# A change to a kernel

A Trainium2 kernel in Tile. Each change is traced through the code before it is run; then its result is given, and at the end why.

## The inputs

From the reference program:

~~~python
D_MODEL = 1024
BATCH = 1
SEQ = 256
DEPTH = 1
MIX_WIDTH = D_MODEL
SGU_GROUPS = 4
SGU_CH = D_MODEL // 8
SGU_WIDTH = SGU_GROUPS * SGU_CH
CHUNK = 128
DIFF_HEADS = 4
DIFF_QK_DIM = D_MODEL // 16
DIFF_V_DIM = 2 * DIFF_QK_DIM
DIFF_QK_WIDTH = DIFF_HEADS * 2 * DIFF_QK_DIM
DIFF_WIDTH = DIFF_HEADS * DIFF_V_DIM
Q_BLOCK = 128
IN_WIDTH = 2 * SGU_WIDTH + 2 * DIFF_QK_WIDTH + DIFF_WIDTH
MEM_LEN = 256
MEM_HEADS = 4
MEM_HEAD_DIM = D_MODEL // MEM_HEADS
MEM_WIDTH = MEM_HEADS * MEM_HEAD_DIM
N_GROUPS = 4
EXPERTS_PER_GROUP = 8
N_EXPERTS = N_GROUPS * EXPERTS_PER_GROUP
TOP_K = 2
D_EXPERT = D_MODEL // 2
EXPERT_BLOCK = 128
RMS_EPS = 1e-6
LN_EPS = 1e-5
N_MIXERS = 2
ATT_HEADS = 8
ATT_HEAD_DIM = D_MODEL // ATT_HEADS
MOBA_BLOCK = 256
MOBA_TOPK = 3
MOBA_QUERY_CHUNK = 32
MLSTM_HEADS = 8
MLSTM_DV = D_MODEL // MLSTM_HEADS
MLSTM_DQK = MLSTM_DV // 2
MLSTM_CHUNK = 64
GATE_SOFTCAP = 15.0
D_FF = 4 * D_MODEL
N_ATTN_LAYERS = (DEPTH + N_MIXERS - 1) // N_MIXERS
def setup_inputs(seed=0):
    out = dict(first_inputs(seed))
    for name, value in second_inputs(seed + 1).items():
        if name != "x":
            out[name + "_2"] = value
    return out
def setup_inputs(seed=0):
    import zlib
    import numpy as np
    out = dict(_drawn_inputs(seed))
    spreads = {}
    factors = {'sgu_ln_b': 3.914,
     'lambda_k1': 4.558,
     'lambda_q2': 4.616,
     'norm_xq': 2.844,
     'norm_mem': 3.618,
     'b_router_group': 50.016,
     'b_router_expert': 30.916,
     'norm_ffn': 3.055}
    for name, (base, spread) in spreads.items():
        noise = np.random.default_rng([zlib.crc32(name.encode()), seed]).standard_normal(out[name].shape)
        drawn = base * np.exp(spread * noise) if base else spread * noise
        out[name] = __import__('jax').numpy.asarray(drawn.astype(out[name].dtype))
    for name, factor in factors.items():
        out[name] = (out[name] * factor).astype(out[name].dtype)
    return out
~~~

## The kernel

This version passes the check below. Parts that the changes do not touch are left out, as marked.

~~~python
from contextlib import ExitStack
import concourse.bass as bass
import concourse.tile as tile
from concourse import mybir
from concourse._compat import with_exitstack
from concourse.bass import ds
F32 = mybir.dt.float32
F32R = mybir.dt.float32r
BF = mybir.dt.bfloat16
I32 = mybir.dt.int32
U32 = mybir.dt.uint32
AF = mybir.ActivationFunctionType
OP = mybir.AluOpType
AX = mybir.AxisListType
NEG = -1.0e30
RMS_EPS = 1e-6
LN_EPS = 1e-5
MAGIC = float(0x5F3759DF)
LAMBDA_INIT = 0.8 - 0.6
CAP = 64
NE = 32
STRIDE = 256
RAW = 6
RAW2 = 2
SPL = 6
POOLQ = (1,)
LEAD, S0, S1, S2, S3 = 5, 2, 3, 3, 4
UNITS = (0, 1, 4, 5, 6, 7, 2, 3)
class K:
    def __init__(self, tc, I, out):
        self.tc = tc
        self.nc = tc.nc
        self.I = I
        self.out = out
        self.raw2 = None
        self.turn = 0
    def raw_tile(self):
        t = self.turn % (RAW + RAW2)
        self.turn += 1
        pool = self.raw if self.raw2 is None or t < RAW else self.raw2
        return pool.tile([128, 2048], F32, name="raw")
# ... lines 42 to 44 left out
def rsqrt(k, v, n, scale=None):
    nc = k.nc
    seed = small(k, n, "rqi", dt=I32)
    nc.vector.tensor_scalar(seed, v.bitcast(I32), -0.5, MAGIC, op0=OP.mult, op1=OP.add)
    r0 = seed.bitcast(F32)
    y, w, u = small(k, n, "rqy"), small(k, n, "rqw"), small(k, n, "rqu")
    r = small(k, n, "rqr", 6)
    if n == 1:
        nc.vector.scalar_tensor_tensor(y, r0, v, r0, op0=OP.mult, op1=OP.mult)
        nc.vector.tensor_scalar(w, y, -1.0, None, op0=OP.add)
        nc.vector.tensor_scalar(u, y, C4, C3 - C4, op0=OP.mult, op1=OP.add)
        t = small(k, 1, "rqt")
        nc.vector.tensor_scalar(t, u, w, C2, op0=OP.mult, op1=OP.add)
        rw = small(k, 1, "rqx")
        if scale is not None:
            rs = small(k, 1, "rqs")
            nc.vector.tensor_mul(rs, r0, scale)
            r0 = rs
        nc.vector.tensor_mul(rw, r0, w)
        t2 = small(k, 1, "rqt")
        nc.vector.tensor_scalar(t2, t, w, C1, op0=OP.mult, op1=OP.add)
        nc.vector.tensor_scalar(r, t2, rw, r0, op0=OP.mult, op1=OP.add)
        return r
    nc.vector.tensor_mul(y, r0, r0)
    nc.vector.tensor_mul(y, y, v)
    nc.vector.tensor_scalar(w, y, -1.0, None, op0=OP.add)
    nc.vector.tensor_scalar(u, w, C4, C3, op0=OP.mult, op1=OP.add)
    nc.vector.tensor_mul(u, u, w)
    nc.vector.scalar_tensor_tensor(u, u, C2, w, op0=OP.add, op1=OP.mult)
    nc.vector.scalar_tensor_tensor(u, u, C1, w, op0=OP.add, op1=OP.mult)
    nc.vector.scalar_tensor_tensor(r, u, 1.0, r0, op0=OP.add, op1=OP.mult)
    return r
class Chunk:
# ... lines 78 to 103 stand in the diff
        hi, lo = self.parts[u // 2]
        s = slice((u % 2) * 512, (u % 2) * 512 + 512)
        return hi[:, s], lo[:, s]
def cols(w, c0):
    return w[:, c0:c0 + 512].rearrange("(kt p) n -> p kt n", p=128)
def rows(w, r0):
    return w[r0:r0 + 512, :].rearrange("(ft p) n -> p ft n", p=128)
def tok(tb):
    return slice(tb * 128, tb * 128 + 128)
def half(n):
    return slice(n * 512, n * 512 + 512)
def mm3(nc, out, lhs, rhs, start, stop):
    (lh, ll), (rh, rl) = lhs, rhs
    nc.tensor.matmul(out, lh, rh, start=start, stop=False, skip_group_check=True)
    nc.tensor.matmul(out, lh, rl, start=False, stop=False, skip_group_check=True)
    nc.tensor.matmul(out, ll, rh, start=False, stop=stop, skip_group_check=True)
def token_major(k, xT, chunk, in_turn=False):
    xh, xl = xT
    ps = [k.acc.tile([128, 512], F32, name="acc") for _ in range(2)]
    order = [(kt, tb) for kt in UNITS for tb in range(2)]
    if in_turn:
        order.sort(key=lambda o: o[1])
    for kt, tb in order:
        t = tok(tb)
        mm3(k.nc, ps[tb], (xh[:, kt, t], xl[:, kt, t]), chunk.unit(kt), kt == UNITS[0], kt == UNITS[-1])
    return ps
def feature_major(k, xT, chunk, pool):
    xh, xl = xT
    for pair in range(2):
        ps = pool.tile([128, 2, 256], F32, name="acc" if pool is k.acc else "wk")
        for r in range(2):
            f = tok(2 * pair + r)
            for kt in UNITS:
                wh, wl = chunk.unit(kt)
                mm3(k.nc, ps[:, r], (wh[:, f], wl[:, f]), (xh[:, kt], xl[:, kt]),
                    kt == UNITS[0], kt == UNITS[-1])
        yield pair, ps
def load_gain(k, name):
    gb = k.pa.tile([128, 1024], F32, name="gb", bufs=2)
    src = k.I[name]
    k.nc.gpsimd.dma_start(gb, bcast_rows(src, 1024))
    return gb
def small(k, n, name, bufs=4, dt=F32):
    return k.sm.tile([128, n], dt, name=name if n <= 2 else name + "8", bufs=bufs if n <= 2 else 2)
def mean_sq(k, src, junk=None):
    m = small(k, 1, "ms", 8)
    if junk is None:
        junk = k.wk.tile([128, 512], F32, name="wk")
    k.nc.scalar.activation(junk, src, AF.Square, scale=1.0 / 32, accum_out=m)
    return m
def rms(k, parts):
    v = small(k, 1, "rv")
    if len(parts) == 1:
        k.nc.vector.tensor_scalar(v, parts[0], RMS_EPS, None, op0=OP.add)
    else:
        k.nc.vector.tensor_scalar(v, parts[0], parts[1], RMS_EPS, op0=OP.add, op1=OP.add)
    return rsqrt(k, v, 1)
def diagonal(k, r):
    diag = k.pa.tile([128, 128], F32, name="diag", bufs=2)
    k.nc.vector.tensor_scalar(diag, k.ident, r, None, op0=OP.mult)
    return diag
def split_T(k, y, xT, tb, r=None, halves=(0, 1)):
    nc = k.nc
    xh, xl = xT
    diag = k.ident if r is None else diagonal(k, r)
    for q in halves:
        ps = k.wk.tile([128, 4, 128], F32, name="wk")
        for j in range(4):
            nc.tensor.matmul(ps[:, j], y[:, tok(4 * q + j)], diag, start=True, stop=True)
        d = (slice(None), slice(4 * q, 4 * q + 4), tok(tb))
        nc.scalar.activation(xh[d], ps, AF.Copy)
        nc.vector.tensor_sub(xl[d], ps, xh[d].bitcast(F32))
def new_T(k):
    xh = k.pa.tile([128, 8, 256], F32R, name="hTh", bufs=2)
    xl = k.pa.tile([128, 8, 256], F32R, name="hTl", bufs=2)
    return xh, xl
def project_add(k, xT, w, gb, perm=False):
    nc, x = k.nc, k.x
    y = k.pa.tile([128, 2, 1024], F32, name="big8", bufs=1)
    parts = [[], []]
    for n in range(2):
        c = Chunk(k, cols(w, n * 512))
        for tb, ps in enumerate(token_major(k, xT, c, in_turn=(n == 1))):
            xs = x[:, tb, half(n)]
            nc.vector.tensor_add(xs, xs, ps)
            parts[tb].append(mean_sq(k, xs))
            gs = gb[:, half(n)]
            ys = y[:, tb, half(n)]
            if perm:
                ys = y[:, tb].rearrange("t (kt p) -> t p kt", kt=8)[:, n * 64:n * 64 + 64]
                xs, gs = (v.rearrange("t (p kt) -> t p kt", kt=8) for v in (xs, gs))
            nc.vector.tensor_mul(ys, xs, gs)
    return y, parts
def setup(k, const):
    nc, I = k.nc, k.I
    x = const.tile([128, 2, 1024], F32, name="x")
    for tb in range(2):
        nc.sync.dma_start(x[:, tb], I["x"][0, tok(tb), :])
    k.x = x
    ident = const.tile([128, 128], F32, name="ident")
    nc.gpsimd.memset(ident, 1.0)
    nc.gpsimd.affine_select(ident, ident, pattern=[[-1, 128]], compare_op=OP.is_equal, fill=0.0,
                            base=0, channel_multiplier=1)
    k.ident = ident
    di = k.pa.tile([128, 384], I32, name="gb", bufs=2)
# ... lines 209 to 216 left out
def softmax_parts(k, s, n, p):
    nc = k.nc
    nm = small(k, n, "nm")
    nc.vector.tensor_reduce(nm, s, axis=AX.X, op=OP.max, negate=True)
    sm = small(k, n, "sme")
    for i in range(n):
        nc.scalar.activation(p[:, i], s[:, i], AF.Exp, bias=nm[:, i:i + 1],
                             accum_out=sm[:, i:i + 1])
# ... lines 225 to 227 left out
def first_mixers(k):
    nc, tc, I = k.nc, k.tc, k.I
    x = k.x
    with ExitStack() as ctx:
# ... lines 232 to 237 left out
        hT = new_T(k)
        y = k.pa.tile([128, 2, 1024], F32, name="big8", bufs=1)
        gmix = k.pa.tile([128, 1024], F32, name="gb", bufs=2)
        nc.sync.dma_start(gmix, bcast_rows(I["norm_mix"], 1024))
        for tb in range(2):
            parts = [mean_sq(k, x[:, tb, half(n)]) for n in range(2)]
# ... lines 244 to 247 left out
        for tb, ps in enumerate(token_major(k, hT, c)):
# ... lines 249 to 251 left out
        for j, ps in feature_major(k, hT, c, k.acc):
            nc.scalar.activation(qT[:, 2 * j:2 * j + 2], ps, AF.Copy, scale=64 ** -0.5)
        gmem = k.pa.tile([128, 1024], F32, name="gb", bufs=2)
        nc.sync.dma_start(gmem, bcast_rows(I["norm_mem"], 1024))
        mem = k.pa.tile([128, 2, 1024], F32, name="big8", bufs=1)
# ... lines 257 to 272 left out
        for j, ps in feature_major(k, hT, c, k.acc):
# ... lines 274 to 277 left out
        nc.vector.tensor_reduce(ls, lt, axis=AX.X, op=OP.add)
# ... lines 279 to 285 left out
        for tb in range(2):
            parts = [mean_sq(k, mem[:, tb, half(n)]) for n in range(2)]
# ... lines 288 to 296 left out
                sp = k.wk.tile([128, 384], F32, name="wk")
# ... lines 298 to 309 left out
        po = []
        def diff_values(h):
            if not po:
                po.extend(k.acc.tile([128, 4, 128], F32, name="acc") for _ in range(2))
            p = S[h][:, 0]
            pt = k.wk.tile([128, 384], F32, name="wk")
# ... lines 316 to 326 left out
        for tb, ps in enumerate(token_major(k, hT, c)):
# ... lines 328 to 341 left out
        for tb in range(2):
# ... lines 343 to 347 left out
        for j, ps in feature_major(k, hT, c, k.acc):
# ... lines 349 to 362 left out
        for j, _ in enumerate(mem_k(0)):
# ... lines 364 to 377 left out
        pw = k.wk.tile([128, 512], F32, name="wk")
# ... lines 379 to 382 left out
        for tb in range(2):
            t = tok(tb)
            sp = k.wk.tile([128, 4, 128], F32, name="wk")
# ... lines 386 to 392 left out
        for _ in mem_k(1):
            pass
        for qb in range(2):
            o = os[qb]
            nc.vector.tensor_mul(o, o, ro[:, qb * 4:qb * 4 + 4, None].to_broadcast([128, 4, 128]))
            pt = k.wk.tile([128, 4, 128], F32, name="wk")
            for h in range(4):
                nc.tensor.transpose(pt[:, h], o[:, h], k.ident)
            t = tok(qb)
            nc.scalar.activation(mh[:, 4:8, t], pt, AF.Copy, scale=subln)
            nc.vector.scalar_tensor_tensor(ml[:, 4:8, t], pt, subln, mh[:, 4:8, t].bitcast(F32),
                                           op0=OP.mult, op1=OP.subtract)
        def mem_v(n):
            c = Chunk(k, cols(wkv, 1024 + n * 512))
            t = a4([128, 2, 512])
            vm.append(t)
            for tb, ps in enumerate(token_major(k, mT, c)):
                nc.scalar.activation(t[:, tb], ps, AF.Copy)
        def mem_q(n, hq):
            c = Chunk(k, cols(I["w_q_mem"][0], n * 512))
            t = a4([128, 4, 256])
            qm.append(t)
            for j, ps in feature_major(k, hq, c, k.acc):
                nc.scalar.activation(t[:, 2 * j:2 * j + 2], ps, AF.Copy, scale=256 ** -0.5)
        y, parts = project_add(k, (mh, ml), I["w_out"][0], gxq)
        hq = new_T(k)
        for tb in range(2):
            split_T(k, y[:, tb], hq, tb, rms(k, parts[tb]))
# ... lines 421 to 423 left out
        def scores(h):
            for qb in range(2):
                sp = k.wk.tile([128, 1, 256], F32, name="wk")
                for d in range(2):
                    f = 2 * h + d
                    nc.tensor.matmul(sp[:, 0], qm[f // 4][:, f % 4, tok(qb)], kmT[f // 4][:, f % 4],
# ... lines 430 to 434 left out
        oT = []
        def attend(h):
            if not oT:
                oT.extend(new_T(k))
            oh, ol = oT
            pT = t2([128, 2, 256])
            for qb in range(2):
                pt = k.wk.tile([128, 2, 128], F32, name="wk")
                for mb in range(2):
                    nc.tensor.transpose(pt[:, mb], PR[h, qb][:, 0, tok(mb)], k.ident)
                nc.scalar.activation(pT[:, :, tok(qb)], pt, AF.Copy)
            po = k.wk.tile([128, 2, 256], F32, name="wk")
            for d in range(2):
                f = 2 * h + d
                for mb in range(2):
                    nc.tensor.matmul(po[:, d], vm[f // 4][:, mb, tok(f % 4)], pT[:, mb],
                                     start=(mb == 0), stop=(mb == 1))
            nc.scalar.activation(oh[:, 2 * h:2 * h + 2], po, AF.Copy)
            nc.vector.tensor_sub(ol[:, 2 * h:2 * h + 2], po, oh[:, 2 * h:2 * h + 2].bitcast(F32))
        scores(0)
        scores(1)
        attend(0)
        attend(1)
        mem_q(1, hq)
        scores(2)
        scores(3)
        mem_v(1)
        attend(2)
        attend(3)
    return tuple(oT)
def route_tables(k, R):
    nc, I = k.nc, k.I
    mp = rp = R.mp
    ii = rp.tile([128, 2, 64], I32, name="ii")
# ... lines 469 to 475 stand in the diff
    ri = rp.tile([128, NE], I32, name="ri")
    nc.gpsimd.iota(ri[0:64], pattern=[[STRIDE, NE]], base=0, channel_multiplier=1)
    nc.gpsimd.iota(ri[64:128], pattern=[[STRIDE, NE]], base=0, channel_multiplier=1)
    R.rowid = rowid = mp.tile([128, NE], F32, name="rowid")
    nc.vector.tensor_copy(rowid, ri)
    gi = rp.tile([128, 16], I32, name="gi")
    nc.gpsimd.iota(gi, pattern=[[2 * STRIDE, 16]], base=0, channel_multiplier=0)
    gbase = rp.tile([128, 16], F32, name="gbase")
    nc.vector.tensor_copy(gbase, gi)
    R.fold = fold = mp.tile([128, 64], F32, name="fold")
    nc.vector.tensor_copy(fold[0:64], k.ident[0:64, 0:64])
    nc.vector.tensor_copy(fold[64:128], k.ident[64:128, 64:128])
    tri = rp.tile([128, 128], BF, name="tri")
    nc.gpsimd.memset(tri, 1.0)
    nc.gpsimd.affine_select(tri, tri, pattern=[[1, 128]], compare_op=OP.is_gt, fill=0.0,
                            base=0, channel_multiplier=-1)
# ... lines 492 to 607 stand in the diff
                                           op0=OP.mult, op1=OP.add)
        ovs = rp.tile([128, 1], F32, name="ovs")
        nc.vector.tensor_reduce(ovs, ov, axis=AX.XY, op=OP.add)
        pf = k.wk.tile([1, 128], F32, name="wk")
        nc.tensor.transpose(pf, ovs, k.ident)
# ... lines 613 to 619 stand in the diff
    nc, tc, I = k.nc, k.tc, k.I
    x = k.x
    wg, wu, wd = I["w_gate"][0], I["w_up"][0], I["w_down"][0]
    R = Routing()
    with ExitStack() as ctx:
        R.mp = mp = ctx.enter_context(tc.tile_pool(name="moe", bufs=1))
        R.rp = mp
        R.P = mp.tile([128, 2, 256], F32, name="P")
        R.sidm = mp.tile([128, 2, 2, 16], F32, name="sidm")
        R.wc = mp.tile([128, NE], F32, name="wc")
        R.wov = mp.tile([128, 2, NE], F32, name="wov")
        R.flag = mp.tile([1, 1], I32, name="flag")
        k.raw2 = R.raw2 = ctx.enter_context(tc.tile_pool(name="raw2", bufs=RAW2))
# ... lines 633 to 640 stand in the diff
            else:
                src = wd[e].rearrange("(p ft) n -> p ft n", p=128)
            return Chunk(k, src, split=False)
# ... lines 644 to 658 stand in the diff
            for tb in range(2):
                s0, s1 = (R.sidm[:, tb, i, g:g + 1] if g else R.sid[:, tb, i:i + 1] for i in range(2))
                d0 = mp.tile([128, 128], F32, name="d0", bufs=2)
                if g == 0:
                    nc.vector.tensor_scalar(d0, R.iof, s0, None, op0=OP.is_equal)
                    nc.vector.scalar_tensor_tensor(D[:, tb], R.iof, s1, d0, op0=OP.is_equal, op1=OP.add)
                else:
                    d1 = mp.tile([128, 128], F32, name="d1", bufs=1)
                    nc.gpsimd.tensor_scalar(d0, R.iof, s0, None, op0=OP.is_equal)
                    nc.gpsimd.tensor_scalar(d1, R.iof, s1, None, op0=OP.is_equal)
                    nc.gpsimd.tensor_tensor(D[:, tb], d0, d1, op=OP.add)
            xg = k.pa.tile([128, 2, 8, 2, 64], F32R, name="hTh", bufs=2)
            XG[g] = xg, D
        def gather(g, q):
            xg, D = XG[g]
            ps = k.wk.tile([128, 4, 128], F32, name="wk")
            for j in range(4):
                for tb in range(2):
                    nc.tensor.matmul(ps[:, j], R.h[:, tb, tok(4 * q + j)], D[:, tb],
                                     start=(tb == 0), stop=(tb == 1))
            src = ps.rearrange("p kt (e s) -> p e kt s", e=2)
            hi, lo = (xg[:, :, 4 * q:4 * q + 4, i] for i in range(2))
            nc.scalar.activation(hi, src, AF.Copy)
            nc.vector.tensor_sub(lo, src, hi.bitcast(F32))
        def gu(e, chunk):
            ps = k.wk.tile([128, 512], F32, name="wk")
            xg = XG[e // 2][0]
            for kt in UNITS:
                st = xg[:, e % 2, kt].rearrange("p h s -> p (h s)")
                for i, w in enumerate(chunk.unit(kt)):
# ... lines 689 to 698 stand in the diff
                    for i, y in enumerate((yh, yl)):
                        nc.tensor.matmul(macc[tb][n], dt[:, tok(tb)], y[:, half(n)], start=False,
                                         stop=(e == NE - 1 and i == 1), skip_group_check=True)
        gsb = {}
        def gate(e):
            ps = gu(e, chunks.pop((e, 0)))
# ... lines 705 to 721 stand in the diff
                split(S0)
                u = mp.tile([128, 512], F32, name="usb", bufs=2)
                nc.vector.tensor_copy(u, ps)
                if pend is not None:
                    scatter(*pend)
                split(S1)
                pt = k.wk.tile([128, 2, 4, 64], F32, name="wk")
                for i, t in enumerate((gsb[e], u)):
                    for f in range(4):
                        nc.tensor.matmul(pt[:, i, f], t[:, f:512:4], R.fold, start=True, stop=True)
                sg = mp.tile([128, 4, 64], F32, name="sg", bufs=2)
                nc.scalar.activation(sg, pt[:, 0], AF.Silu)
                a = mp.tile([128, 4, 64], F32, name="a", bufs=2)
                nc.vector.tensor_mul(a, sg, pt[:, 1])
                ahl = mp.tile([128, 4, 2, 64], F32R, name="ahl", bufs=2)
                nc.vector.tensor_copy(ahl[:, :, 0], a)
                nc.vector.tensor_sub(ahl[:, :, 1], a, ahl[:, :, 0].bitcast(F32))
                g = e // 2 + 1
                if g < NE // 2:
                    gather(g, e % 2)
# ... lines 742 to 748 stand in the diff
                    f, n = divmod(u, 2)
                    st = ahl[:, f].rearrange("p a b -> p (a b)")
                    for i, w in enumerate(c.unit(u)):
                        nc.tensor.matmul(py[n], st, w, start=(u < 2 and i == 0),
                                         stop=(u in UNITS[-2:] and i == 1), skip_group_check=True)
                t0 = mp.tile([128, 2, 256], F32, name="t0", bufs=1)
                nc.gpsimd.tensor_scalar(t0, R.P, R.rowid[:, e:e + 1], None, op0=OP.is_equal)
                dt = mp.tile([128, 256], F32R, name="dt", bufs=2)
                nc.gpsimd.tensor_tensor(dt, t0[:, 0], t0[:, 1], op=OP.add)
                if e % 2 == 1 and g + 1 < NE // 2:
                    one_hots(g + 1)
                split(12 - S0 - S1 - S2 - S3)
                y8 = k.pa.tile([128, 2, 1024], F32R, name="hTl", bufs=2)
                yh, yl = y8[:, 0], y8[:, 1]
                for n in range(2):
                    s = half(n)
                    nc.scalar.activation(yh[:, s], py[n], AF.Copy, scale=R.wc[:, e:e + 1])
                    nc.vector.scalar_tensor_tensor(yl[:, s], py[n], R.wc[:, e:e + 1], yh[:, s].bitcast(F32),
                                                   op0=OP.mult, op1=OP.subtract)
                pend = (e, dt, yh, yl)
                if e == 0:
                    gf = load_gain(k, "norm_final")
                    g1 = load_gain(k, "norm_mix_pre_2")
                    nc.gpsimd.tensor_tensor(g1, g1, gf, op=OP.mult)
        scatter(*pend)
        k.raw2 = None
        wq = I["attn_w_qkv_2"][0]
        ahead = [Chunk(k, cols(wq, c0), split=(c0 == 0)) for c0 in (0, 1024, 2048)]
        spill(k, R, macc)
    return macc, gf, g1, ahead
def spill(k, R, macc):
    nc, tc, I = k.nc, k.tc, k.I
    n_over = nc.values_load(R.flag[0:1, 0:1], min_val=0, max_val=512)
    with tc.If(n_over > 0):
        hT = k.pa.tile([128, 8, 256], F32, name="hTl", bufs=2)
        for kt in range(8):
            ps = k.wk.tile([128, 256], F32, name="wk")
            for tb in range(2):
                nc.tensor.transpose(ps[:, tok(tb)], R.h[:, tb, tok(kt)], k.ident)
            nc.scalar.activation(hT[:, kt], ps, AF.Copy)
        with tc.For_i(0, NE, 1) as e:
            def half_load(name, j):
                w = R.raw2.tile([128, 2048], F32, name="raw")
                src = I[name][0][ds(e, 1)].rearrange("o (p a) n -> p (o a) n", p=128)
# ... lines 793 to 795 left out
            pg = [[k.wk.tile([128, 512], F32, name="wk") for _ in range(2)] for _ in range(2)]
            for i, name in enumerate(("w_gate", "w_up")):
                for j in range(2):
                    w = half_load(name, j)
                    for kt in range(4):
                        for tb in range(2):
                            nc.tensor.matmul(pg[tb][i], hT[:, 4 * j + kt, tok(tb)], w[:, half(kt)],
                                             start=(j == 0 and kt == 0), stop=(j == 1 and kt == 3))
            aT = []
            for tb in range(2):
                a = R.mp.tile([128, 512], F32, name="gsb", bufs=2)
                nc.scalar.activation(a, pg[tb][0], AF.Silu)
                nc.vector.tensor_mul(a, a, pg[tb][1])
                pt = k.wk.tile([128, 4, 128], F32, name="wk")
                for f in range(4):
                    nc.tensor.transpose(pt[:, f], a[:, f:512:4], k.ident)
                t = R.mp.tile([128, 4, 128], F32, name="usb", bufs=2)
                nc.scalar.activation(t, pt, AF.Copy)
                aT.append(t)
            py = [[k.wk.tile([128, 512], F32, name="wk") for _ in range(2)] for _ in range(2)]
# ... lines 816 to 843 left out
def second(k, macc, gf, gG, ahead):
    nc, tc, I = k.nc, k.tc, k.I
    x = k.x
    with ExitStack() as ctx:
        p3 = ctx.enter_context(tc.tile_pool(name="p3", bufs=1))
        def a4(shape, dt=F32):
            return p3.tile(shape, dt, name="a4", bufs=6)
        ones = p3.tile([128, 128], F32, name="ones")
        nc.gpsimd.memset(ones, 1.0)
        hT = new_T(k)
        y = k.pa.tile([128, 2, 1024], F32, name="big8", bufs=1)
        vs = p3.tile([128, 4], F32, name="vs")
        for tb in range(2):
# ... lines 857 to 860 left out
        for tb in range(2):
            px, py = [], []
            for n in range(2):
                xs, ys = x[:, tb, half(n)], y[:, tb, half(n)]
# ... lines 865 to 873 left out
        rb = p3.tile([128, 256], F32, name="rb")
        pr = k.wk.tile([128, 256], F32, name="wk")
        for tb in range(2):
            nc.tensor.matmul(pr[:, tok(tb)], ones, diagonal(k, r4[:, 2 + tb:3 + tb]), start=True, stop=True)
        nc.vector.tensor_copy(rb, pr)
        for tb in range(2):
# ... lines 880 to 883 left out
        oh, ol = new_T(k)
# ... lines 885 to 887 left out
        for hf in range(2):
# ... lines 889 to 900 left out
            for hh in range(4):
                h = 4 * hf + hh
                sp = k.wk.tile([128, 384], F32, name="wk")
# ... lines 904 to 907 left out
                pt = k.wk.tile([128, 384], F32, name="wk")
# ... lines 909 to 917 left out
                po = k.wk.tile([128, 256], F32, name="wk")
# ... lines 919 to 926 left out
        for tb in range(2):
            nc.gpsimd.tensor_tensor(xg[tb], x[:, tb], g2, op=OP.mult)
        nc.gpsimd.tensor_tensor(gmg, gm, g2, op=OP.mult)
        acc = [[], []]
        ug = k.pa.tile([128, 2, 1024], F32, name="big8", bufs=1)
        z = [a4([128, 1024]) for _ in range(2)]
        parts = [[], []]
# ... lines 934 to 939 left out
        hT = new_T(k)
        s2 = []
        for tb in range(2):
# ... lines 943 to 961 left out
        acc = [[k.acc.tile([128, 512], F32, name="acc") for _ in range(2)] for _ in range(2)]
# ... lines 963 to 974 left out
        def down(j, a):
            ah, al = a
            c = Chunk(k, rows(wd, j * 512))
            order = [(tb, u // 2, u % 2) for u in UNITS for tb in range(2)]
# ... lines 979 to 989 left out
        ug = k.pa.tile([128, 2, 1024], F32, name="big8", bufs=1)
        for tb in range(2):
# ... lines 992 to 994 left out
def model(ctx: ExitStack, tc: tile.TileContext, I, out):
    k = K(tc, I, out)
    const = ctx.enter_context(tc.tile_pool(name="const", bufs=1))
    k.sm = ctx.enter_context(tc.tile_pool(name="small", bufs=1))
    k.raw = ctx.enter_context(tc.tile_pool(name="rawp", bufs=RAW))
    k.whi = ctx.enter_context(tc.tile_pool(name="whip", bufs=SPL))
    k.wlo = ctx.enter_context(tc.tile_pool(name="wlop", bufs=SPL))
    k.pa = ctx.enter_context(tc.tile_pool(name="pa", bufs=1))
    k.acc = ctx.enter_context(tc.tile_pool(name="accp", bufs=4, space=bass.MemoryType.PSUM))
    k.wk = ctx.enter_context(tc.tile_pool(name="wkp", bufs=4, space=bass.MemoryType.PSUM))
    setup(k, const)
    oT = first_mixers(k)
# ... lines 1007 to 1031 left out
~~~

## The check

Each version is built for the chip and then run in the instruction-level simulator with its race detector on. The run must end, and the outputs must be finite and agree with the reference within bounds. A version can fail by a data race, a semaphore race, a deadlock, NaN or inf, wrong values, a read of memory that it has not written, or a refusal by the build. The simulator fills memory that was never written with NaN and refuses most reads of bytes that still belong to an earlier tile. Tile gives a tile its slot at its first write; tiles of one tag take their slots in the order in which the code first writes them, while other ready work may be reordered; a deadlock over slots is found when the kernel is built.

## Change 1, to the kernel above

~~~diff
--- before.py
+++ after.py
@@ -78,26 +78,29 @@
     def __init__(self, k, src, split=True):
         self.k = k
         a, n = src.shape[1:]
-        self.raw, self.parts = [], []
+        self.raw, self.his, self.parts = [], [], []
         for h in range(2):
             raw = k.raw_tile()
             k.nc.sync.dma_start(raw.rearrange("p (a n) -> p a n", n=n), src[:, h * a // 2:(h + 1) * a // 2])
             self.raw.append(raw)
         if split:
             self.split()
-    def split_one(self):
-        k, nc = self.k, self.k.nc
-        i = len(self.parts)
-        r = self.raw[i // 2][:, (i % 2) * 1024:(i % 2) * 1024 + 1024]
-        hi = k.whi.tile([128, 1024], F32R, name="whi")
-        nc.scalar.activation(hi, r, AF.Copy)
+    def quarter(self, i):
+        return self.raw[i // 2][:, (i % 2) * 1024:(i % 2) * 1024 + 1024]
+    def high(self):
+        hi = self.k.whi.tile([128, 1024], F32R, name="whi")
+        self.k.nc.scalar.activation(hi, self.quarter(len(self.his)), AF.Copy)
+        self.his.append(hi)
+        return len(self.his) == 4
+    def low(self):
+        k, i = self.k, len(self.parts)
         lo = k.wlo.tile([128, 1024], F32R, name="wlo")
-        eng = nc.gpsimd if i in POOLQ else nc.vector
-        eng.tensor_tensor(lo, r, hi.bitcast(F32), op=OP.subtract)
-        self.parts.append((hi, lo))
+        eng = k.nc.gpsimd if i in POOLQ else k.nc.vector
+        eng.tensor_tensor(lo, self.quarter(i), self.his[i].bitcast(F32), op=OP.subtract)
+        self.parts.append((self.his[i], lo))
         return i == 3
     def split(self):
-        while not self.split_one():
+        while not (self.high(), self.low())[1]:
             pass
         return self
     def unit(self, u):
@@ -469,7 +472,7 @@
     nc.gpsimd.iota(ii, pattern=[[STRIDE, 2], [1, 64]], base=0, channel_multiplier=0)
     R.iof = iof = mp.tile([128, 128], F32, name="iof")
     nc.vector.tensor_copy(iof, ii.rearrange("p a b -> p (a b)"))
-    im = rp.tile([128, 2, 64], I32, name="im")
+    im = rp.tile([128, 2, 64], I32, name="ii")
     nc.gpsimd.iota(im, pattern=[[0, 2], [1, 64]], base=0, channel_multiplier=0)
     imod = rp.tile([128, 128], F32, name="imod")
     nc.vector.tensor_copy(imod, im.rearrange("p a b -> p (a b)"))
@@ -492,116 +495,142 @@
     ones = rp.tile([128, 128], BF, name="ones")
     nc.gpsimd.memset(ones, 1.0)
     wr = rp.tile([128, 8, 36], F32, name="wr")
-    nc.gpsimd.dma_start(wr[:, :, 0:4], I["w_router_group"][0].rearrange("(p kt) n -> p kt n", p=128))
-    nc.gpsimd.dma_start(wr[:, :, 4:36], I["w_router_expert"][0].rearrange("(p kt) n -> p kt n", p=128))
+    nc.gpsimd.dma_start(wr[:, :, 0:4], I["w_router_group"][0].rearrange("(kt p) n -> p kt n", p=128))
+    nc.gpsimd.dma_start(wr[:, :, 4:36], I["w_router_expert"][0].rearrange("(kt p) n -> p kt n", p=128))
+    gc = rp.tile([128, 8], F32, name="gc")
+    nc.gpsimd.dma_start(gc, I["norm_ffn"].rearrange("o (kt p) -> p (o kt)", p=128))
+    nc.vector.tensor_mul(wr, wr, gc[:, :, None].to_broadcast([128, 8, 36]))
     rb = rp.tile([128, 36], F32, name="rb")
     nc.gpsimd.dma_start(rb[:, 0:4], bcast_rows(I["b_router_group"], 4))
     nc.gpsimd.dma_start(rb[:, 4:36], bcast_rows(I["b_router_expert"], 32))
     R.tables = imod, gbase, tri, ones, wr, rb
-def route(k, R, y, parts):
-    nc, x = k.nc, k.x
-    mp = rp = R.mp
-    imod, gbase, tri, ones, wr, rb = R.tables
-    hT = k.pa.tile([128, 8, 256], F32, name="hTl", bufs=2)
-    gp = rp.tile([128, 2, 8], F32, name="gp")
-    nc.vector.memset(gp, NEG)
-    lg = rp.tile([128, 2, NE], F32, name="lg")
-    g8 = rp.tile([128, 2, 8], F32, name="g8")
-    gi8 = rp.tile([128, 2, 8], U32, name="gi8")
-    g1 = rp.tile([128, 2, 4], F32, name="g1")
-    ep = rp.tile([128, 2, 4, 8], F32, name="ep")
-    el = rp.tile([128, 2, 8], F32, name="el")
-    e8 = rp.tile([128, 2, 8], F32, name="e8")
-    ei = rp.tile([128, 2, 8], U32, name="ei")
-    eid = rp.tile([128, 2, 2], F32, name="eid")
-    oh = rp.tile([128, 2, 2, NE], F32, name="oh")
-    M = rp.tile([128, 2, NE], BF, name="M")
-    op = rp.tile([128, 4, NE], F32, name="op")
-    pos = rp.tile([128, 2, 2], F32, name="pos")
-    R.sid = sid = rp.tile([128, 2, 2], F32, name="sid")
-    lp = k.wk.tile([128, 2, 36], F32, name="wk")
-    for tb in range(2):
-        for q in range(2):
-            ps = k.wk.tile([128, 4, 128], F32, name="wk")
-            for j in range(4):
-                nc.tensor.transpose(ps[:, j], y[:, tb, tok(4 * q + j)], k.ident)
-            if q:
-                nc.scalar.activation(hT[:, 4 * q:4 * q + 4, tok(tb)], ps, AF.Copy)
-            else:
-                nc.vector.tensor_copy(hT[:, 4 * q:4 * q + 4, tok(tb)], ps)
-        r = rms(k, parts[tb])
+class Router:
+    def __init__(self, k, R):
+        self.k, self.R = k, R
+        rp = R.mp
+        self.hT = k.pa.tile([128, 8, 256], F32, name="hTl", bufs=2)
+        self.gp = rp.tile([128, 2, 8], F32, name="gp")
+        k.nc.vector.memset(self.gp, NEG)
+        self.lg = rp.tile([128, 2, NE], F32, name="lg")
+        self.g8 = rp.tile([128, 2, 8], F32, name="g8")
+        self.gi8 = rp.tile([128, 2, 8], U32, name="gi8")
+        self.e8 = rp.tile([128, 2, 8], F32, name="e8")
+        self.oh = rp.tile([128, 2, 2, NE], F32, name="oh")
+        self.pos = rp.tile([128, 2, 2], F32, name="pos")
+        self.lp = [k.wk.tile([128, 2, 36], F32, name="wk")]
+    def transposed(self, tb, n, copy):
+        nc = self.k.nc
+        ps = self.k.wk.tile([128, 4, 128], F32, name="wk")
+        for j in range(4):
+            nc.tensor.transpose(ps[:, j], self.k.x[:, tb, tok(4 * n + j)], self.k.ident)
+        out = self.hT[:, 4 * n:4 * n + 4, tok(tb)]
+        if copy is nc.scalar:
+            copy.activation(out, ps, AF.Copy)
+        else:
+            copy.tensor_copy(out, ps)
+    def logits(self, tb):
+        wr = self.R.tables[4]
         for kt in range(8):
-            nc.tensor.matmul(lp[:, tb], hT[:, kt, tok(tb)], wr[:, kt], start=(kt == 0), stop=(kt == 7))
+            self.k.nc.tensor.matmul(self.lp[0][:, tb], self.hT[:, kt, tok(tb)], wr[:, kt],
+                                    start=(kt == 0), stop=(kt == 7))
+    def groups(self, tb, r):
+        nc, lp, rb, gp = self.k.nc, self.lp[0], self.R.tables[5], self.gp
         nc.vector.scalar_tensor_tensor(gp[:, tb, 0:4], lp[:, tb, 0:4], r, rb[:, 0:4],
                                        op0=OP.mult, op1=OP.add)
-        nc.vector.scalar_tensor_tensor(lg[:, tb], lp[:, tb, 4:36], r, rb[:, 4:36], op0=OP.mult, op1=OP.add)
-        nc.vector.max(g8[:, tb], gp[:, tb])
-        nc.vector.max_index(gi8[:, tb], g8[:, tb], gp[:, tb])
-        nc.scalar.activation(y[:, tb], y[:, tb], AF.Copy, scale=r)
-    R.h = y
-    gidx = gi8[:, :, 0:1]
-    nc.vector.tensor_tensor(g1, R.iof[:, None, 0:4].to_broadcast([128, 2, 4]),
-                            gidx.to_broadcast([128, 2, 4]), op=OP.is_equal)
-    nc.vector.tensor_mul(ep.rearrange("p t g e -> p (t g) e"), lg.rearrange("p t (g e) -> p (t g) e", g=4),
-                         g1.rearrange("p t g -> p (t g)")[:, :, None].to_broadcast([128, 8, 8]))
-    nc.vector.tensor_reduce(el, ep.rearrange("p t g e -> p t e g"), axis=AX.X, op=OP.add)
-    for tb in range(2):
-        nc.vector.max(e8[:, tb], el[:, tb])
-        nc.vector.max_index(ei[:, tb], e8[:, tb], el[:, tb])
-    nc.vector.scalar_tensor_tensor(eid, gidx.to_broadcast([128, 2, 2]), 8.0, ei[:, :, 0:2],
-                                   op0=OP.mult, op1=OP.add)
-    eid4 = eid.rearrange("p t k -> p (t k)")
-    nc.vector.tensor_tensor(oh.rearrange("p t k e -> p (t k) e"),
-                            R.iof[:, None, 0:NE].to_broadcast([128, 4, NE]),
-                            eid4[:, :, None].to_broadcast([128, 4, NE]), op=OP.is_equal)
-    nc.vector.tensor_add(M, oh[:, :, 0], oh[:, :, 1])
-    pp = k.wk.tile([128, 2, NE], F32, name="wk")
-    nc.tensor.matmul(pp[:, 0], tri, M[:, 0], start=True, stop=True)
-    nc.tensor.matmul(pp[:, 1], ones, M[:, 0], start=True, stop=False)
-    nc.tensor.matmul(pp[:, 1], tri, M[:, 1], start=False, stop=True)
-    for i in range(4):
-        tb, kk = divmod(i, 2)
-        nc.vector.scalar_tensor_tensor(op[:, i], oh[:, tb, kk], 1.0, pp[:, tb], op0=OP.mult,
-                                       op1=OP.mult, accum_out=pos[:, tb, kk:kk + 1])
-    nc.vector.scalar_tensor_tensor(sid, eid, float(STRIDE), pos, op0=OP.mult, op1=OP.add)
-    def weights():
-        for tb in range(2):
-            nc.vector.tensor_tensor(R.sidm[:, tb], sid[:, tb, :, None].to_broadcast([128, 2, 16]),
+        nc.vector.scalar_tensor_tensor(self.lg[:, tb], lp[:, tb, 4:36], r, rb[:, 4:36],
+                                       op0=OP.mult, op1=OP.add)
+        nc.vector.max(self.g8[:, tb], gp[:, tb])
+        nc.vector.max_index(self.gi8[:, tb], self.g8[:, tb], gp[:, tb])
+    def experts(self):
+        nc, R, rp, oh = self.k.nc, self.R, self.R.mp, self.oh
+        g1 = rp.tile([128, 2, 4], F32, name="g1")
+        ep = rp.tile([128, 2, 4, 8], F32, name="ep")
+        el = rp.tile([128, 2, 8], F32, name="el")
+        ei = rp.tile([128, 2, 8], U32, name="ei")
+        self.eid = eid = rp.tile([128, 2, 2], F32, name="eid")
+        gidx = self.gi8[:, :, 0:1]
+        nc.vector.tensor_tensor(g1, R.iof[:, None, 0:4].to_broadcast([128, 2, 4]),
+                                gidx.to_broadcast([128, 2, 4]), op=OP.is_equal)
+        nc.vector.tensor_mul(ep.rearrange("p t g e -> p (t g) e"),
+                             self.lg.rearrange("p t (g e) -> p (t g) e", g=4),
+                             g1.rearrange("p t g -> p (t g)")[:, :, None].to_broadcast([128, 8, 8]))
+        nc.vector.tensor_reduce(el, ep.rearrange("p t g e -> p t e g"), axis=AX.X, op=OP.add)
+        for tb in range(2):
+            nc.vector.max(self.e8[:, tb], el[:, tb])
+            nc.vector.max_index(ei[:, tb], self.e8[:, tb], el[:, tb])
+        nc.vector.scalar_tensor_tensor(eid, gidx.to_broadcast([128, 2, 2]), 8.0, ei[:, :, 0:2],
+                                       op0=OP.mult, op1=OP.add)
+        eid4 = eid.rearrange("p t k -> p (t k)")
+        nc.vector.tensor_tensor(oh.rearrange("p t k e -> p (t k) e"),
+                                R.iof[:, None, 0:NE].to_broadcast([128, 4, NE]),
+                                eid4[:, :, None].to_broadcast([128, 4, NE]), op=OP.is_equal)
+        self.M = M = rp.tile([128, 2, NE], BF, name="M")
+        nc.vector.tensor_add(M, oh[:, :, 0], oh[:, :, 1])
+    def counts(self):
+        nc, M = self.k.nc, self.M
+        tri, ones = self.R.tables[2:4]
+        self.pp = pp = self.k.wk.tile([128, 2, NE], F32, name="wk")
+        nc.tensor.matmul(pp[:, 0], tri, M[:, 0], start=True, stop=True)
+        nc.tensor.matmul(pp[:, 1], ones, M[:, 0], start=True, stop=False)
+        nc.tensor.matmul(pp[:, 1], tri, M[:, 1], start=False, stop=True)
+    def slots(self):
+        nc, R = self.k.nc, self.R
+        op = R.mp.tile([128, 4, NE], F32, name="op")
+        R.sid = R.mp.tile([128, 2, 2], F32, name="sid")
+        for i in range(4):
+            tb, kk = divmod(i, 2)
+            nc.vector.scalar_tensor_tensor(op[:, i], self.oh[:, tb, kk], 1.0, self.pp[:, tb], op0=OP.mult,
+                                           op1=OP.mult, accum_out=self.pos[:, tb, kk:kk + 1])
+        nc.vector.scalar_tensor_tensor(R.sid, self.eid, float(STRIDE), self.pos, op0=OP.mult, op1=OP.add)
+    def slots_by_group(self):
+        nc, R, gbase = self.k.nc, self.R, self.R.tables[1]
+        for tb in range(2):
+            nc.vector.tensor_tensor(R.sidm[:, tb], R.sid[:, tb, :, None].to_broadcast([128, 2, 16]),
                                     gbase[:, None, :].to_broadcast([128, 2, 16]), op=OP.subtract)
+    def exps(self):
+        nc, rp, gp, e8 = self.k.nc, self.R.mp, self.gp, self.e8
         gn = rp.tile([128, 2], F32, name="gn")
-        nc.vector.tensor_scalar(gn, g8[:, :, 0], -1.0, None, op0=OP.mult)
+        nc.vector.tensor_scalar(gn, self.g8[:, :, 0], -1.0, None, op0=OP.mult)
+        d = rp.tile([128, 2], F32, name="d")
+        nc.vector.tensor_sub(d, e8[:, :, 1], e8[:, :, 0])
         ge = rp.tile([128, 2, 4], F32, name="ge")
-        gs = rp.tile([128, 2], F32, name="gs")
+        self.gs = gs = rp.tile([128, 2], F32, name="gs")
         for tb in range(2):
             nc.scalar.activation(ge[:, tb], gp[:, tb, 0:4], AF.Exp, bias=gn[:, tb:tb + 1],
                                  accum_out=gs[:, tb:tb + 1])
-        d = rp.tile([128, 2], F32, name="d")
-        nc.vector.tensor_sub(d, e8[:, :, 1], e8[:, :, 0])
-        ed = rp.tile([128, 2], F32, name="ed")
-        nc.scalar.activation(ed, d, AF.Exp)
+        self.ed = rp.tile([128, 2], F32, name="ed")
+        nc.scalar.activation(self.ed, d, AF.Exp)
+    def weights(self):
+        k, nc, R, rp = self.k, self.k.nc, self.R, self.R.mp
+        imod = R.tables[0]
         den = rp.tile([128, 2], F32, name="den")
-        nc.vector.scalar_tensor_tensor(den, ed, 1.0, gs, op0=OP.add, op1=OP.mult)
-        w = rp.tile([128, 2, 2], F32, name="w")
+        nc.vector.scalar_tensor_tensor(den, self.ed, 1.0, self.gs, op0=OP.add, op1=OP.mult)
+        self.w = w = rp.tile([128, 2, 2], F32, name="w")
         nc.vector.reciprocal(w[:, :, 0], den)
-        nc.vector.tensor_mul(w[:, :, 1], w[:, :, 0], ed)
-        for kk in range(2):
-            ps = k.wk.tile([128, 256], F32, name="wk")
-            for tb in range(2):
-                nc.tensor.transpose(ps[:, tok(tb)], sid[:, tb, kk:kk + 1].to_broadcast([128, 128]), k.ident)
-            nc.vector.tensor_copy(R.P[:, kk], ps)
+        nc.vector.tensor_mul(w[:, :, 1], w[:, :, 0], self.ed)
         pw = k.wk.tile([128, NE], F32, name="wk")
         for i in range(4):
             tb, kk = divmod(i, 2)
             po = rp.tile([128, 128], F32, name="po", bufs=2)
-            nc.vector.tensor_scalar(po, imod, pos[:, tb, kk:kk + 1], None, op0=OP.is_equal)
+            nc.vector.tensor_scalar(po, imod, self.pos[:, tb, kk:kk + 1], None, op0=OP.is_equal)
             wf = rp.tile([128, NE], F32, name="wf", bufs=2)
-            nc.vector.tensor_scalar(wf, oh[:, tb, kk], w[:, tb, kk:kk + 1], None, op0=OP.mult)
+            nc.vector.tensor_scalar(wf, self.oh[:, tb, kk], w[:, tb, kk:kk + 1], None, op0=OP.mult)
             nc.tensor.matmul(pw, po, wf, start=(i == 0), stop=(i == 3))
         nc.vector.tensor_copy(R.wc, pw)
+    def rows(self):
+        k, nc, R = self.k, self.k.nc, self.R
+        ps = k.wk.tile([128, 2, 256], F32, name="wk")
+        for kk in range(2):
+            for tb in range(2):
+                nc.tensor.transpose(ps[:, kk, tok(tb)], R.sid[:, tb, kk:kk + 1].to_broadcast([128, 128]),
+                                    k.ident)
+        nc.vector.tensor_copy(R.P, ps)
+    def overflow(self):
+        k, nc, R, rp, oh = self.k, self.k.nc, self.R, self.R.mp, self.oh
         ov = rp.tile([128, 2, 2], F32, name="ov")
-        nc.vector.tensor_scalar(ov, pos, float(CAP), None, op0=OP.is_ge)
+        nc.vector.tensor_scalar(ov, self.pos, float(CAP), None, op0=OP.is_ge)
         wo = rp.tile([128, 2, 2], F32, name="wo")
-        nc.vector.tensor_mul(wo, w, ov)
+        nc.vector.tensor_mul(wo, self.w, ov)
         for tb in range(2):
             nc.vector.tensor_scalar(R.wov[:, tb], oh[:, tb, 0], wo[:, tb, 0:1], None, op0=OP.mult)
             nc.vector.scalar_tensor_tensor(R.wov[:, tb], oh[:, tb, 1], wo[:, tb, 1:2], R.wov[:, tb],
@@ -613,7 +642,6 @@
         ff = rp.tile([1, 1], F32, name="ff")
         nc.vector.tensor_reduce(ff, pf, axis=AX.X, op=OP.add)
         nc.vector.tensor_copy(R.flag, ff)
-    return weights
 class Routing:
     pass
 def moe(k, oT):
@@ -633,8 +661,14 @@
         k.turn = 0
         gain = load_gain(k, "norm_ffn")
         route_tables(k, R)
-        y, parts = project_add(k, oT, I["w_o_mem"][0], gain, perm=True)
-        weights = route(k, R, y, parts)
+        w_o = I["w_o_mem"][0]
+        parts = [[], []]
+        c = Chunk(k, cols(w_o, 0))
+        for tb, ps in enumerate(token_major(k, oT, c)):
+            xs = x[:, tb, 0:512]
+            nc.vector.tensor_add(xs, xs, ps)
+            parts[tb].append(mean_sq(k, xs, mp.tile([128, 512], F32, name="usb", bufs=2)))
+        last = Chunk(k, cols(w_o, 512))
         def load(e, kind):
             if kind < 2:
                 src = (wg, wu)[kind][e].rearrange("(p kt) n -> p kt n", p=128)
@@ -644,15 +678,27 @@
         order = [(0, 0)]
         for e in range(NE):
             order += [(e, 1)] + [(e + 1, 0)] * (e + 1 < NE) + [(e, 2)]
-        chunks, loaded = {}, []
+        chunks, loaded, lows = {}, [], []
+        def load_ahead():
+            while order and len(loaded) < (RAW + RAW2) // 2:
+                c = order.pop(0)
+                chunks[c] = load(*c)
+                loaded.append(chunks[c])
+        def his(n):
+            for _ in range(n):
+                load_ahead()
+                if loaded:
+                    lows.append(loaded[0])
+                    if loaded[0].high():
+                        loaded.pop(0)
+        def los(n):
+            for c in lows[:n]:
+                c.low()
+            del lows[:n]
         def split(n):
             for _ in range(n):
-                while order and len(loaded) < (RAW + RAW2) // 2:
-                    c = order.pop(0)
-                    chunks[c] = load(*c)
-                    loaded.append(chunks[c])
-                if loaded and loaded[0].split_one():
-                    loaded.pop(0)
+                his(1)
+                los(1)
         XG = {}
         def one_hots(g):
             D = mp.tile([128, 2, 128], F32, name="D", bufs=2)
@@ -689,10 +735,6 @@
                     nc.tensor.matmul(ps, st, w, start=(kt == UNITS[0] and i == 0),
                                      stop=(kt == UNITS[-1] and i == 1))
             return ps
-        one_hots(0)
-        gather(0, 0)
-        gather(0, 1)
-        macc = [[k.acc.tile([128, 512], F32, name="acc") for _ in range(2)] for _ in range(2)]
         def scatter(e, dt, yh, yl):
             for tb in range(2):
                 for n in range(2):
@@ -705,17 +747,69 @@
             g = mp.tile([128, 512], F32, name="gsb", bufs=2)
             nc.scalar.activation(g, ps, AF.Copy)
             gsb[e] = g
-        split(4)
-        gate(0)
-        weights()
-        for tb in range(2):
+        q = Router(k, R)
+        y = R.h = k.pa.tile([128, 2, 1024], F32, name="big8", bufs=1)
+        acc = [k.acc.tile([128, 512], F32, name="acc") for _ in range(2)]
+        def project(tb, units):
+            xh, xl = oT
+            for kt in units:
+                mm3(nc, acc[tb], (xh[:, kt, tok(tb)], xl[:, kt, tok(tb)]), last.unit(kt),
+                    kt == UNITS[0], kt == UNITS[-1])
+        def add(tb):
+            xs = x[:, tb, 512:1024]
+            nc.vector.tensor_add(xs, xs, acc[tb])
+            parts[tb].append(mean_sq(k, xs, mp.tile([128, 512], F32, name="usb", bufs=2)))
+            for n in range(2):
+                out = y[:, tb].rearrange("t (kt p) -> t p kt", kt=8)[:, n * 64:n * 64 + 64]
+                xs, gs = (v[:, half(n)].rearrange("t (p kt) -> t p kt", kt=8) for v in (x[:, tb], gain))
+                nc.gpsimd.tensor_tensor(out, xs, gs, op=OP.mult)
+        def init(tb):
             for n in range(2):
                 nc.tensor.matmul(macc[tb][n], k.ident, x[:, tb, half(n)], start=True, stop=False,
                                  skip_group_check=True)
-        one_hots(1)
-        split(LEAD)
+        order_of = {nc.tensor.engine, nc.scalar.engine, nc.vector.engine}
+        with tc.manual_schedule(engines=order_of):
+            project(0, UNITS)
+            q.transposed(0, 0, nc.scalar)
+            q.transposed(1, 0, nc.vector)
+            his(2)
+            add(0)
+            project(1, UNITS[:4])
+            q.transposed(0, 1, nc.scalar)
+            r0 = rms(k, parts[0])
+            nc.scalar.activation(y[:, 0], y[:, 0], AF.Copy, scale=r0)
+            los(2)
+            project(1, UNITS[4:])
+            q.logits(0)
+            add(1)
+            q.transposed(1, 1, nc.scalar)
+            r1 = rms(k, parts[1])
+            q.groups(0, r0)
+            his(1)
+            nc.scalar.activation(y[:, 1], y[:, 1], AF.Copy, scale=r1)
+            his(3)
+            q.logits(1)
+            macc = [[k.acc.tile([128, 512], F32, name="acc") for _ in range(2)] for _ in range(2)]
+            init(0)
+            q.groups(1, r1)
+            q.experts()
+            q.counts()
+            init(1)
+            q.slots()
+            one_hots(0)
+            los(2)
+            gather(0, 0)
+            q.exps()
+            q.slots_by_group()
+            los(1)
+            gather(0, 1)
+            one_hots(1)
+            los(1)
+            his(2)
+            gate(0)
+            his(1)
+            los(3)
         pend = None
-        order_of = {nc.tensor.engine, nc.scalar.engine, nc.vector.engine}
         with tc.manual_schedule(engines=order_of):
             for e in range(NE):
                 ps = gu(e, chunks.pop((e, 1)))
@@ -742,7 +836,12 @@
                 split(S2)
                 if e + 1 < NE:
                     gate(e + 1)
+                if e == 0:
+                    q.weights()
+                    q.rows()
                 split(S3)
+                if e == 1:
+                    q.overflow()
                 c = chunks.pop((e, 2))
                 py = [k.wk.tile([128, 512], F32, name="wk") for _ in range(2)]
                 for u in UNITS:
~~~

### Trace

1. Hunks in order.
- `Chunk`: `split_one` becomes `quarter`, `high` (ACT writes tag `whi`, appends to `his`) and `low` (DVE, or GpSimd for i = 1, writes tag `wlo`, appends to `parts`).
- `route_tables`: `im` takes tag `ii`; `wr` loads as `(kt p)`; new `gc` [128,8] multiplies `wr`.
- `route` becomes `Router`, with transposes of `k.x`, and `lp`, `pp`, `pw`, `ps` in `wk`; both `R.P` planes come through one bank.
- `moe` prologue: `project_add` is unrolled, with junk in tag `usb` and the second half in chunk `last`.
- `split` becomes `load_ahead`, `his`, `los`.
- A manual schedule covers PE, ACT and DVE before the loop; `macc` is now allocated inside it, after `q.logits(1)`.
- Loop: `q.weights()` and `q.rows()` at e = 0, `q.overflow()` at e = 1.

2. Does tag `ii` in a bufs=1 pool lose data? `ii` is last read by `nc.vector.tensor_copy(iof, ...)`, traced before the iota into `im`. The second tile takes the slot after that reader. Both are [128,2,64] I32. Closed. SBUF loses 512 bytes and gains 32 for `gc`.

3. Do the router weights still pair with the right features? `transposed` puts feature 128·kt + p on partition p of `hT[:, kt]`, since `tok(4 * n + j)` slices plain `x`. `wr[p, kt]` now holds row 128·kt + p, and `gc[p, kt]` is the gain at 128·kt + p. So logits = r·Σ x·g·w + b, the old quantity with the products reassociated. `gc` is a DMA of 1024 four-byte runs: slow, but legal by the printed form, and well below a descriptor limit. The rearrangement needs `norm_ffn` to be two-dimensional with a leading 1; its shape is not printed.

4. Is `y` still what `gather` expects? `add` writes `y[:, tb]` through `"t (kt p) -> t p kt"` at p from 64n to 64n+63, from x and gain viewed as `(p kt)`: the same permutation that `project_add` used under `perm=True`. GpSimd does it with SBUF operands only. ACT then scales in place by `r0` or `r1`, both before `gather(0, 0)`. `R.h = y` also serves `spill`. Closed.

5. Are all names bound? `scatter` refers to `macc`, assigned in `moe` before the first call. `R.sid` is set in `slots()`, ahead of `one_hots(0)`; `R.sidm` in `slots_by_group()`, ahead of `one_hots(1)`. `self.M`, `self.eid`, `self.pp`, `self.gs`, `self.ed` and `self.w` are each set before the method that reads them. `R.wc` and `R.P` are written at e = 0 after `gate(1)`, before `t0` and before the `yh` scaling. `R.flag` and `R.wov` come at e = 1, long before `spill`. `copy is nc.scalar` relies on the engine attribute being one object, its ordinary use.

6. PSUM `acc`, four slots. `token_major(k, oT, c)` takes two and the adds free them; `acc[0]`, `acc[1]` take two. `init(0)` writes `macc[0]` into the first pair, `init(1)` writes `macc[1]` after `add(1)`. All readers of the projections are on DVE before. No cycle.

7. PSUM `wk`, four slots. First writes run: `transposed(0,0)`, `(1,0)`, `(0,1)`, `lp`, `(1,1)`, `pp`, `gather(0,0)`, `gather(0,1)`, gate 0. `lp` gets its slot at `logits(0)` and keeps it until `groups(1)`; the others last until their own reads are done. Could `logits(1)`, with start at kt = 0, damage `lp[:, 0]`? The Trainium skill's PSUM page says the first matmul clears bits over the bank, not data, and column block 0 has finished accumulating by then. `groups(0)` on DVE and `logits(1)` on PE share a bank; Tile serializes two engines on one bank of a tensor. Closed.

8. In-order engines, first half. PE: project(0), transposes (0,0), (1,0), half of project(1), transpose (0,1), the rest, `logits(0)`, transpose (1,1), `logits(1)`. ACT's mean square in `add(0)` waits for DVE's add, which waits for project(0) and for the copy of transpose (1,0) ahead of it on DVE. DVE's `r0` waits for that ACT sum. ACT's scaling by `r0` waits for DVE and GpSimd. `add(1)` on DVE waits for PE's project(1), which needs `last` and `oT` and, through transpose (0,1) ahead of its second half, `add(0)`. PE's transpose (1,1) waits for that add. No edge points back.

9. `whi`, six slots, counted. `last` holds four; `his(2)` makes six. `his(1)` and `his(3)` add four, each taking a slot `last` gives back once project(1) is through on PE, earlier in code. Now the six are quarters 0..3 of (0,0) and 0,1 of (0,1). Then `his(2)` stands before `gate(0)` and wants slots seven and eight. Is this a deadlock?

10. The slots come back as `gu(0)` reads (0,0) on PE. That needs `xg` hi and lo (ACT and DVE, before `his(2)`) and the lows of (0,0): `los(2)` early gives 0 and 1, `los(2)` after `one_hots(0)` gives 2 and 3. Nothing in `gu(0)` needs the blocked ACT instruction; of `gate(0)`, only the later copy to `gsb` sits behind it. PE's own order leads to `gu(0)` unhindered. Would a manual schedule refuse such look-ahead? The passing loop shows it: at e = 0, nine highs less two consumed chunks leave one live after `gu(0,1)`; `split(S0)` and `split(S1)` make six; `split(S2)` asks for three more ahead of `gate(e + 1)`, which frees them. The same pattern, so the build resolves it.

11. `wlo`: 4 + 2 = 6, then after `last` is freed 2+2+1+1 = 6, and `los(3)` follows `gate(0)`, which frees four. Fits. Totals before the loop: highs 2+1+3+2+1 = 9, lows 2+2+1+1+3 = 9, equal to the old `split(4)` plus `split(LEAD)`. So the loop starts in its former state. With `loaded` empty too, once `order` has run out, `his` skips and `lows[:1]` is empty; the last trips are harmless.

12. Raw tiles. Turns: c 0,1; `last` 2,3; (0,0) 4,5; (0,1) 6,7; (1,0) 0,1; (0,2) 2,3. The second trip of `his(3)` loads (1,1) into turns 4,5 while lows 2 and 3 of (0,0) have still to read turn 5. The release depends on all accessors, so the sync DMA waits for the later `los(2)` on DVE. No high before the loop touches (1,1): the ninth belongs to (1,0). SP is outside the ordered engines, and its earlier loads are ahead of it. No cycle, no stale read.

13. Tags `hTh` and `hTl`, two each: `oT` plus `hT` or `xg` 0; `xg` 1 and `y8` follow the end of project(1) and `logits(1)`. `gb`: `gain` is done before `g1` at e = 0. `usb` junk is written and released on ACT. `ms` uses four of eight. Closed.

14. Late work. At e = 0, `pw` and the `rows` tile take `wk` after the gate tile in code order; DVE produces `po` and `wf` ahead of each matmul. `ps[:, kk, tok(tb)]` fills exactly 2 KiB, one bank, and transposes accumulate nothing. `pf` at e = 1 lies before `py`. No chain closes.

15. Weighing: no fault was met. The riskiest new access is the `whi` allocation of `his(2)` ahead of `gate(0)`; it is closed by `gu` reading `chunks.pop((e, 0))` on PE without need of those highs. Leftover doubts are the `gc` rearrangement and reassociated logits near a tie. The forecast is a pass.

Verdict before the run: it passes the check (chance of passing: 86 in 100).

### Result

The version deadlocked.

~~~text
DeadlockException: Deadlock detected!
Tile gb_8111 (needed by I-8112, InstDMACopy from kernel.py::147) is waiting for a slot of tag 'gb' (without tag= or offset=, a tile's tag is its name) of pool 'pa' (bufs=2); all of that tag's slots are held by gb_2769, gb_2771.
Tile dt_3274 (needed by I-3275, InstTensorTensor from kernel.py::856) is waiting for a slot of tag 'dt' (without tag= or offset=, a tile's tag is its name) of pool 'moe' (bufs=2); all of that tag's slots are held by dt_2942, dt_3114.
Tile t0_3444 (needed by I-3445, InstTensorScalarPtr from kernel.py::854) is waiting for a slot of tag 't0' (without tag= or offset=, a tile's tag is its name) of pool 'moe' (bufs=1); all of that tag's slots are held by t0_3272.
Tile D_3608 (needed by I-3613, InstTensorTensor from kernel.py::715) is waiting for a slot of tag 'D' (without tag= or offset=, a tile's tag is its name) of pool 'moe' (bufs=2); all of that tag's slots are held by D_2944, D_3276.
Tile d1_3615 (needed by I-3617, InstTensorScalarPtr from kernel.py::714) is waiting for a slot of tag 'd1' (without tag= or offset=, a tile's tag is its name) of pool 'moe' (bufs=1); all of that tag's slots are held by d1_3610.
Tile d0_3941 (needed by I-3943, InstTensorScalarPtr from kernel.py::713) is waiting for a slot of tag 'd0' (without tag= or offset=, a tile's tag is its name) of pool 'moe' (bufs=2); all of that tag's slots are held by d0_3609, d0_3614.
Tile whi_2891 (needed by I-2892, InstActivation from kernel.py::92) is waiting for a slot of tag 'whi' (without tag= or offset=, a tile's tag is its name) of pool 'whip' (bufs=6); all of that tag's slots are held by whi_2817, whi_2821, whi_2852, whi_2856, whi_2864, whi_2887.
Tile raw_2901 (needed by I-2902, InstDMACopy from kernel.py::84) is waiting for a slot of tag 'raw' (without tag= or offset=, a tile's tag is its name) of pool 'rawp' (bufs=6); all of that tag's slots are held by raw_2664, raw_2734, raw_2736, raw_2860, raw_2862, raw_2899.
[cut]
~~~

## Trying a fix

`whi_2891` waits for one of six `whi` slots; raw and GpSimd lines follow from that stall, and the message is cut. Counting highs (9 before the loop, 12 at e = 0), it is the 31st, second of `split(S3)` at e = 1. The six holders are highs 25 to 30; 25 to 28 are chunk (1, 2), freed only by e = 1's `py` matmuls. The change put `q.overflow()` between. On PE its transpose `pf` stands before those matmuls and needs `ovs`; on DVE `ovs` stands behind the lows of `split(S3)`, which need high 31 on ACT. That closes the circle. A repair must put `overflow`'s DVE work ahead of those lows. Calling it before `split(S3)`, where `weights` and `rows` already stand, does so with nothing else moved.

~~~diff
--- before.py
+++ after.py
@@ -840,7 +840,7 @@
                     q.weights()
                     q.rows()
-                split(S3)
                 if e == 1:
                     q.overflow()
+                split(S3)
                 c = chunks.pop((e, 2))
                 py = [k.wk.tile([128, 512], F32, name="wk") for _ in range(2)]
~~~

At e = 1, `ovs` now waits only for the lows of `split(S2)`, whose highs get slots from `gate(2)`, ahead of `pf` on PE. The `py` matmuls then free chunk (1, 2) without needing high 31. `pf` takes the `wk` slot that `u` has freed, so four still suffice, and SBUF is unchanged. The remaining risk is a later slot circle or a value fault that this stall hid, such as a near tie in the reassociated router logits. Chance of passing: 88 in 100.

The patched version passed the check.

The patched version passes, which confirms that the place of `q.overflow()` behind `split(S3)` was the fault; it was not run on a chip. The patch cures it by reordering two calls and adds no wait of its own. It gives up only the written order in which the S3 lows came first on DVE; `overflow` has no work on ACT. Calling `q.overflow()` after the loop of `py` matmuls should serve too, untried, since `pf` would then stand behind the matmuls that free chunk (1, 2). So the sentence above that a repair must put `overflow`'s DVE work ahead of those lows is too strict.

## Why change 1 failed

`tc.manual_schedule(engines=order_of)` keeps PE, ACT and DVE in written order. So look-ahead past the free slots of a tag is safe only if the instruction that frees the next slot does not wait, through operands, slots or the order of an engine, for the blocked allocation. In the first kernel the same transpose ran in `weights()`, before the loop and outside the manual schedule, with no S3 split queued ahead of it.

On a chip. The build stops while the instructions are being ordered, so no program exists and nothing reaches a chip.

The trace in hindsight. Step 14 went wrong: "`pf` at e = 1 lies before `py`. No chain closes." It noticed the position on PE, but did not check the place of the operand `ovs` on DVE, behind the three lows of `split(S3)` that run there (the low of quarter 1 of (2,1) is on GpSimd, by `POOLQ`).

Step 10 prepared the miss. It counted `whi` for `split(S2)`, found three tiles asked for ahead of `gate(e + 1)`, and stopped; its closing "The same pattern, so the build resolves it" leaned on the passing loop. Carried on at e = 1, the count is 5 + 4 = 9 against six slots at `split(S3)`, with relief only from `py`. The printed order at e = 0, with `q.weights()` and `q.rows()` before `split(S3)`, showed the contrast that the patched version now follows at e = 1. The counts in steps 9, 11 and 12 hold on recount.

To carry over. When a block that crosses engines is moved into a manually ordered loop, count the slots at every look-ahead allocation around it. Then check that neither the instruction which frees the slot nor one ahead of it on its own engine needs work that waits for the blocked allocation.
